# A change to a kernel

A Trainium2 kernel in raw Bass for eight cores. Each change is traced through the code before it is run; then its result is given, and at the end why.

## The inputs

From the reference program:

~~~python
D_MODEL = 1024
BATCH = 32
SEQ = 256
DEPTH = 2
DEC_BATCH = 4
DEC_SEQ = 2048
PAST_LEN = 256
GRID_W = 64
HEAD_DIM = 128
N_Q_HEADS = 4
N_KV_HEADS = 2
Q_PER_KV = N_Q_HEADS // N_KV_HEADS
ATTN_WIDTH = N_Q_HEADS * HEAD_DIM
KV_WIDTH = N_KV_HEADS * HEAD_DIM
WINDOW = 128
BLOCK = 128
ATTN_SCALE = HEAD_DIM ** -0.5
ROPE_BASE = 10000.0
NEG_INF = -1e30
RNN_WIDTH = 512
RNN_BLOCKS = 8
RNN_BLOCK_W = RNN_WIDTH // RNN_BLOCKS
CONV_W = 4
CONV_PAD_LEFT = 2
LRU_C = 8.0
AB_IN_WIDTH = ATTN_WIDTH + 2 * KV_WIDTH + 2 * RNN_WIDTH
AB_SPLITS = (ATTN_WIDTH, ATTN_WIDTH + KV_WIDTH, ATTN_WIDTH + 2 * KV_WIDTH, ATTN_WIDTH + 2 * KV_WIDTH + RNN_WIDTH)
AB_MIX_WIDTH = ATTN_WIDTH + RNN_WIDTH
CHUNK = 128
SGU_WIDTH = D_MODEL
SGU_GROUPS = 8
SGU_GROUP_W = SGU_WIDTH // SGU_GROUPS
N_EXPERTS = 16
EXPERT_FF = 2048
EC_FACTOR = 2
N_EVEN = (DEPTH + 1) // 2
N_ODD = DEPTH // 2
ALPHA = (2 * DEPTH) ** 0.25
BETA = (8 * DEPTH) ** -0.25
LN_EPS = 1e-6
def setup_inputs(seed: int = 0) -> dict:
    key = jax.random.key(seed)
    ks = iter(jax.random.split(key, 64))
    f32 = jnp.float32
    def nrm(shape, std):
        return jax.random.normal(next(ks), shape, f32) * std
    def gain(shape):
        return 1.0 + nrm(shape, 0.02)
    a_init = jax.random.uniform(next(ks), (N_EVEN, 2, RNN_WIDTH), f32, minval=0.9, maxval=0.999) ** (1.0 / LRU_C)
    return {
        "x_prompt": nrm((BATCH, SEQ, D_MODEL), 1.0),
        "x_sample": nrm((DEC_BATCH, DEC_SEQ, D_MODEL), 1.0),
        "cache_k": nrm((DEC_BATCH, N_EVEN, PAST_LEN, N_KV_HEADS, HEAD_DIM), 1.0),
        "cache_v": nrm((DEC_BATCH, N_EVEN, PAST_LEN, N_KV_HEADS, HEAD_DIM), 1.0),
        "state_rglru": nrm((DEC_BATCH, N_EVEN, 2, RNN_WIDTH), 0.5),
        "c": nrm((DEC_BATCH, D_MODEL), 1.0),
        "c_ctx": nrm((D_MODEL,), 1.0),
        "mod_w": nrm((DEPTH, D_MODEL, 6 * D_MODEL), 0.5 * D_MODEL ** -0.5),
        "mod_b": nrm((DEPTH, 6 * D_MODEL), 0.02),
        "ln_mix_g": gain((DEPTH, D_MODEL)),
        "ln_mix_b": nrm((DEPTH, D_MODEL), 0.02),
        "ln_ffn_g": gain((DEPTH, D_MODEL)),
        "ln_ffn_b": nrm((DEPTH, D_MODEL), 0.02),
        "ab_in_w": nrm((N_EVEN, D_MODEL, AB_IN_WIDTH), D_MODEL ** -0.5),
        "attn_sink": nrm((N_EVEN, N_Q_HEADS), 0.5),
        "rnn_conv_w": nrm((N_EVEN, CONV_W, RNN_WIDTH), CONV_W ** -0.5),
        "rnn_conv_b": nrm((N_EVEN, RNN_WIDTH), 0.02),
        "lru_wa": nrm((N_EVEN, 2, RNN_BLOCKS, RNN_BLOCK_W, RNN_BLOCK_W), RNN_BLOCK_W ** -0.5),
        "lru_ba": nrm((N_EVEN, 2, RNN_WIDTH), 0.05),
        "lru_wx": nrm((N_EVEN, 2, RNN_BLOCKS, RNN_BLOCK_W, RNN_BLOCK_W), RNN_BLOCK_W ** -0.5),
        "lru_bx": nrm((N_EVEN, 2, RNN_WIDTH), 0.05),
        "lru_lambda": jnp.log(a_init) - jnp.log1p(-a_init),
        "ab_out_w": nrm((N_EVEN, AB_MIX_WIDTH, D_MODEL), BETA * AB_MIX_WIDTH ** -0.5),
        "sgu_in_w": nrm((N_ODD, D_MODEL, 2 * SGU_WIDTH), D_MODEL ** -0.5),
        "sgu_in_b": nrm((N_ODD, 2 * SGU_WIDTH), 0.02),
        "sgu_ln_g": gain((N_ODD, SGU_WIDTH)),
        "sgu_ln_b": nrm((N_ODD, SGU_WIDTH), 0.02),
        "sgu_spatial_w": nrm((N_ODD, SGU_GROUPS, CHUNK, CHUNK), 0.5 * CHUNK ** -0.5),
        "sgu_spatial_b": 1.0 + nrm((N_ODD, SGU_GROUPS, CHUNK), 0.1),
        "sgu_out_w": nrm((N_ODD, SGU_WIDTH, D_MODEL), BETA * SGU_WIDTH ** -0.5),
        "router_w": nrm((DEPTH, D_MODEL, N_EXPERTS), D_MODEL ** -0.5),
        "moe_w1": nrm((DEPTH, N_EXPERTS, D_MODEL, EXPERT_FF), D_MODEL ** -0.5),
        "moe_w3": nrm((DEPTH, N_EXPERTS, D_MODEL, EXPERT_FF), D_MODEL ** -0.5),
        "moe_w2": nrm((DEPTH, N_EXPERTS, EXPERT_FF, D_MODEL), BETA * EXPERT_FF ** -0.5),
    }
~~~

## The kernel

This version passes the check below. Parts that the changes do not touch are left out, as marked.

~~~python
import numpy as np
from contextlib import ExitStack
import concourse.bass as bass
import concourse.mybir as mybir
from concourse.bass_utils import run_bass_kernel_spmd
F32 = mybir.dt.float32
BF16 = mybir.dt.bfloat16
# ... lines 8 to 13 stand in the diff
NT = 16
KC = 8
# ... lines 16 to 19 left out
NE = 16
GRP = 2
NIT = NT * 2
VR = {}
# ... lines 24 to 30 stand in the diff
RR = {}
for _l in range(2):
# ... lines 33 to 39 left out
class Region:
    def __init__(self, nc, base, size):
        self.nc, self.base, self.size, self.top = nc, base, size, 0
    def alloc(self, name, shape, dt):
        off = (self.top + 63) // 64 * 64
        n = int(np.prod(shape[1:]))
        nb = n * (2 if dt == BF16 else 4)
        assert off + nb <= self.size, f"{name}: {off + nb} > {self.size}"
        self.top = off + nb
        t = self.nc.alloc_sbuf_tensor_at(name, [shape[0], n], dt, offset=self.base + off)
        ap = t[:, :]
        if len(shape) == 3:
            ap = ap.rearrange("p (a b) -> p a b", b=shape[2])
        elif len(shape) == 4:
            ap = ap.rearrange("p (a b c) -> p a b c", b=shape[2], c=shape[3])
        return ap
    def sub(self, size):
# ... lines 57 to 60 left out
class Count:
    def __init__(self, sem):
        self.sem, self.n = sem, 0
    def up(self):
        self.n += 1
        return 1
class Piece:
    def __init__(self, src, shape, slot, nth):
        self.src, self.shape, self.slot, self.nth = src, shape, slot, nth
def build_program():
    nc = bass.Bass("TRN2", target_bir_lowering=False)
    def din(name, shape):
        return nc.dram_tensor(name, list(shape), F32, kind="ExternalInput").ap()
    x_in = din("x_in", [T, D])
    vecs = din("vecs", [NV, 128])
    rowsrc = din("rowsrc", [NR, D])
# ... lines 77 to 82 stand in the diff
    ab_out_w = din("ab_out_w", [D, D])
    bd_d = din("bd", [16, 128, 128])
    sgu_in_w = din("sgu_in_w", [D, 2 * D])
# ... lines 86 to 95 left out
    with es:
        base = (int(nc.sbuf_base) + 63) // 64 * 64
        A = Region(nc, base, int(nc.sbuf_usable_end) - base)
        ps = [es.enter_context(nc.psum_tensor(f"ps{i}", [P, 512], F32))[:, :] for i in range(8)]
        def sem(name):
            return es.enter_context(nc.semaphore(name))
        identf = A.alloc('identf', [P, 128], F32)
# ... lines 103 to 110 stand in the diff
        modc = A.alloc('modc', [P, 2, 16], F32)
        esink = A.alloc('esink', [P, 4], F32)
        nsp = A.alloc('nsp', [P, 8], F32)
        rw = A.alloc('rw', [P, 2, 8, 16], BF16)
        R1 = A.sub(NT * D * 4)
        xres = Region(nc, R1.base, R1.size).alloc('xres', [P, NT, D], F32)
# ... lines 117 to 123 left out
        P4 = A.sub((A.size - A.top - 64) // 64 * 64)
        def over(region):
            return Region(nc, region.base + (region.top + 63) // 64 * 64, region.size - (region.top + 63) // 64 * 64)
# ... lines 127 to 133 stand in the diff
        pieces = {}
        held = [0] * 6
        def piece(tag, W2d, c0, ncols, slot):
# ... lines 137 to 211 left out
        vec_ld, rw_ld, const_ok, vec_tr, vec_ok, sc_ok = (sem(n) for n in ('vec_ld', 'rw_ld', 'const_ok', 'vec_tr', 'vec_ok', 'sc_ok'))
# ... lines 213 to 215 left out
        row_add = sem('row_add')
        vst = over(R1).alloc('vst', [NV, 128], F32)
        rows_at = {}
# ... lines 219 to 255 left out
        def dve_row(e, dv, l, i, dst, key, nth, plus1=False):
# ... lines 257 to 317 left out
        ln_var, ln_std, ln_nrm, ln_xn, ln_g, ln_b = (sem(f'ln_{k}') for k in ('var', 'std', 'nrm', 'xn', 'g', 'b'))
        class LN:
            def __init__(self, nth, nth_b=0):
                self.at, self.at_b = NT * nth, NT * nth_b
        def dve_ln(e, dv, L, tc, st, xn, lng):
            s = st[:, 16 * (tc % 2):16 * (tc % 2) + 16]
            e.bn_stats(out=s[:, 0:6], in_=xres[:, tc, 0:512]).then_inc(dv.sem, dv.up())
            e.bn_stats(out=s[:, 6:12], in_=xres[:, tc, 512:1024]).then_inc(dv.sem, dv.up())
            e.wait_ge(dv.sem, dv.n)
            e.bn_aggr(out=s[:, 12:14], in_=s[:, 0:12]).then_inc(ln_var, 1)
            e.wait_ge(ln_std, L.at + tc + 1)
            e.reciprocal(out=s[:, 14:15], in_=s[:, 14:15]).then_inc(dv.sem, dv.up())
            e.wait_ge(dv.sem, dv.n)
            e.tensor_scalar(out=s[:, 15:16], in0=s[:, 12:13], scalar1=s[:, 14:15], scalar2=-1.0, op0=ALU.mult,
                            op1=ALU.mult).then_inc(ln_nrm, 1)
            e.wait_ge(ln_xn, L.at + tc + 1)
            e.tensor_tensor(out=xn, in0=xn, in1=lng, op=ALU.mult).then_inc(ln_g, 1)
        def act_ln(e, L, tc, st, xn, src):
            s = st[:, 16 * (tc % 2):16 * (tc % 2) + 16]
            e.wait_ge(ln_var, L.at + tc + 1)
            e.activation(out=s[:, 14:15], in_=s[:, 13:14], func=AF.Sqrt, bias=LN_EPS, scale=1.0).then_inc(ln_std, 1)
            e.wait_ge(ln_nrm, L.at + tc + 1)
            if tc >= 2:
                e.wait_ge(ln_b, L.at_b + tc - 1)
            e.activation(out=xn, in_=src, func=AF.Identity, bias=s[:, 15:16], scale=s[:, 14:15]).then_inc(ln_xn, 1)
        ep = {}
        for l in range(2):
            ep[l] = {k: sem(f'ep{l}_{k}') for k in ('mm', 'gm', 'sum')}
# ... lines 346 to 362 left out
        def dve_epilogue(e, dv, l, rows):
            q = ep[l]
            for tc in range(NT):
                if l == 0:
                    e.wait_ge(xres_ld[tc % 4], 16 * (tc // 4 + 1))
                for dh in range(2):
                    i = tc * 2 + dh
                    e.wait_ge(q['mm'], i + 1)
                    e.tensor_tensor(out=tmpg[dh], in0=ps[4 + i % 4], in1=rows['g2'][:, dh * 512:(dh + 1) * 512],
                                    op=ALU.mult).then_inc(q['gm'], 1)
                    xs = xres[:, tc, dh * 512:(dh + 1) * 512]
                    e.wait_ge(q['gm'], i + 1)
                    e.scalar_tensor_tensor(out=xs, in0=xs, scalar=ALPHA, in1=tmpg[dh], op0=ALU.mult,
                                           op1=ALU.add).then_inc(q['sum'], 1)
                e.wait_ge(q['sum'], 2 * tc + 2)
                dve_ln(e, dv, q['ln'], tc, stt_, xnb[tc % 2], rows['lng'])
        def pool_epilogue(e, gp, l, rows):
            L = ep[l]['ln']
            for tc in range(NT):
                xn = xnb[tc % 2]
                e.wait_ge(ln_g, L.at + tc + 1)
                e.tensor_tensor(out=xres[:, tc, :], in0=xn, in1=rows['lnb'], op=ALU.add).then_inc(gp.sem, gp.up())
                e.wait_ge(gp.sem, gp.n)
                e.tensor_tensor(out=xn, in0=xres[:, tc, :], in1=rows['s4p'], op=ALU.mult).then_inc(gp.sem, gp.up())
                e.wait_ge(gp.sem, gp.n)
                e.tensor_tensor(out=xm_tok[:, tc, :], in0=xn, in1=rows['s3'], op=ALU.add).then_inc(ln_b, 1)
        m_r = Region(nc, P4.base, P4.size)
# ... lines 390 to 426 stand in the diff
            pe_cols(e, 0)
            e.wait_ge(cols_ok, 1)
# ... lines 429 to 440 left out
            it = 0
# ... lines 442 to 604 left out
            for half in range(2):
                e.drain().then_inc(w_used[wv[half].slot], 1)
            meet(e, 'pe')
            for i in (2, 3, 4):
                pe_row(e, 1, i)
            pe_epilogue(e, 1, [uT[:, kc, :] for kc in range(8)])
# ... lines 611 to 675 stand in the diff
                for fg in range(4):
                    p1, p3, p2 = (pieces[f'{nm}_{l}_{e_}_{fg}'] for nm in ('w1', 'w3', 'w2'))
# ... lines 678 to 689 stand in the diff
                        if fc == 3:
                            mm.then_inc(w_used[p1.slot], 1)
                        if fc == 0:
                            e.wait_ge(*wfull(p3))
# ... lines 694 to 720 stand in the diff
            meet(e, 'pe')
            meet(e, 'pe')
        def act_prog(e):
            ac = Count(sa)
            e.wait_ge(vec_ok, 1)
            e.activation(out=sc, in_=vcol('c', 0, 8), func=AF.Silu).then_inc(sc_ok, 1)
            e.activation(out=esink, in_=vcol('sink', 0, 4), func=AF.Exp).then_inc(ac.sem, ac.up())
            e.activation(out=nsp, in_=vcol('lam', 0, 8), func=AF.Exp, scale=-1.0).then_inc(ac.sem, ac.up())
            e.wait_ge(ac.sem, ac.n)
            e.activation(out=nsp, in_=nsp, func=AF.Ln, bias=1.0).then_inc(ac.sem, ac.up())
# ... lines 731 to 795 left out
            for i in range(32):
                e.wait_ge(u_mm, i + 1)
                e.activation(out=uT[:, i // 4, (i % 4) * 512:(i % 4 + 1) * 512], in_=ps[i % 4], func=AF.Gelu_apprx_tanh,
                             bias=vcol('sgub_u', i // 4)).then_inc(u_ev, 1)
# ... lines 800 to 809 left out
            for tc in range(NT):
                act_ln(e, ep[1]['ln'], tc, stt_, xnb[tc % 2], xres[:, tc, :])
# ... lines 812 to 843 stand in the diff
            e.wait_ge(sc_ok, 1)
            e.tensor_copy(out=scB, in_=sc.unsqueeze(2).to_broadcast([P, 8, 128])).then_inc(dv.sem, dv.up())
            e.wait_ge(sa, 3)
            e.tensor_scalar(out=nsp, in0=nsp, scalar1=-8.0, scalar2=None, op0=ALU.mult).then_inc(dv.sem, dv.up())
# ... lines 848 to 854 left out
            for it in range(24):
                tg, i2 = it % 4, it % 2
                if it >= 2:
                    e.wait_ge(rope_add, it - 1)
                e.wait_ge(qk_mm, 2 * it + 1)
                e.tensor_tensor(out=t1[i2], in0=ps[0], in1=ropeC[:, tg * 512:(tg + 1) * 512], op=ALU.mult).then_inc(rope_mul, 1)
# ... lines 861 to 897 left out
            for c in range(4):
# ... lines 899 to 903 left out
                for i in range(1, 4):
                    ins = e.scalar_tensor_tensor(out=xc, in0=xrp[:, :, i:i + 256], scalar=vcol('convw', i * 4 + c), in1=xc, op0=ALU.mult, op1=ALU.add)
# ... lines 906 to 945 left out
            for tc in range(NT + 1):
# ... lines 947 to 966 left out
                if tc >= 1:
                    tb = tc - 1
                    i2 = tb % 2
                    for hh in range(2):
                        e.wait_ge(sx_mm, 2 * tb + hh + 1)
                        e.tensor_tensor(out=mxs[i2][:, hh * 512:(hh + 1) * 512], in0=ps[2 + hh + 2 * i2], in1=spb[:, hh * 512:(hh + 1) * 512],
                                        op=ALU.add).then_inc(sx_add, 1)
# ... lines 974 to 977 left out
                    e.tensor_tensor(out=ug, in0=ug, in1=mxs[i2].rearrange("p (g q) -> p g q", q=128), op=ALU.mult).then_inc(dv.sem, dv.up())
# ... lines 979 to 985 left out
            dve_epilogue(e, dv, 1, rows1)
# ... lines 987 to 1057 stand in the diff
                    slot = (e_ % GRP) * 4 + fg
                    if grp >= 1:
# ... lines 1060 to 1080 stand in the diff
                    scatter_add(NE // GRP - 1, tc - 1)
            scatter_add(NE // GRP - 1, NT - 1)
# ... lines 1083 to 1095 stand in the diff
                e.dma_start(out=rw[:, l], in_=router_w[l].rearrange("(kc p) n -> p kc n", p=128)).then_inc(rw_ld, 16)
            meet(e, 'pool')
# ... lines 1098 to 1101 left out
            for it in range(24):
                i2, tg = it % 2, it % 4
                dst = qT[:, it // 4, tg * 512:(tg + 1) * 512] if it < 16 else kT[:, it // 4 - 4, tg * 512:(tg + 1) * 512]
                e.wait_ge(rope_mul, 2 * it + 2)
                e.tensor_tensor(out=dst, in0=t1[i2], in1=t2[i2], op=ALU.add).then_inc(rope_add, 1)
# ... lines 1107 to 1115 left out
            for c in range(4):
# ... lines 1117 to 1123 left out
                e.tensor_scalar(out=xc, in0=xrp[:, :, 0:256], scalar1=vcol('convw', c), scalar2=vcol('convb', c), op0=ALU.mult,
                                op1=ALU.add).then_inc(cv_0, 1)
                for dr in range(2):
                    e.wait_ge(gt_ev, 16 * c + 8 * dr + 8)
                    e.tensor_tensor(out=i_t[dr], in0=i_t[dr], in1=xc2, op=ALU.mult).then_inc(r_ix, 1)
                e.wait_ge(r_cp, 2 * c + 2)
                e.tensor_tensor(out=hs[0], in0=hs[0], in1=hs[1], op=ALU.add).then_inc(r_sum, 1)
            meet(e, 'pool')
            issue(e, 'modr0_5_1')
            for k in ('s3', 's4p'):
# ... lines 1134 to 1140 stand in the diff
                i2 = tc % 2
                e.wait_ge(ln_g, sln.at + tc + 1)
# ... lines 1143 to 1146 left out
                e.tensor_tensor(out=vnb[i2], in0=vt[i2], in1=lb, op=ALU.add).then_inc(svn, 1)
            meet(e, 'pool')
# ... lines 1149 to 1170 stand in the diff
            meet(e, 'pool')
        def sp_prog(e):
# ... lines 1173 to 1181 left out
            e.dma_start(out=ropeC, in_=rope_d[:, 0:T]).then_inc(rope_ld, 16)
            e.dma_start(out=ropeS, in_=rope_d[:, T:2 * T]).then_inc(rope_ld, 16)
# ... lines 1184 to 1197 left out
            for tc in range(NT):
                e.dma_start(out=xres[:, tc, :], in_=x_in[tc * 128:(tc + 1) * 128, :]).then_inc(xres_ld[tc % 4], 16)
# ... lines 1200 to 1206 left out
            for nm, key in (('modb1_2', 'g2'), ('modb1_3', 's3'), ('modb1_4', 's4p'), ('ln_mix_g1', 'lng'), ('ln_mix_b1', 'lnb')):
                sp_row(e, nm, key, rows1[key])
# ... lines 1209 to 1222 stand in the diff
        l1 = Region(nc, P4.base, P4.size)
        uT = l1.alloc('uT', [P, 8, T], BF16)
        B2u = Region(nc, B2.base, B2.size)
        vb, lg, lb, spb = (B2u.alloc(f'row1_{n}', [P, D], F32) for n in ('vb', 'lg', 'lb', 'spb'))
# ... lines 1227 to 1258 left out
        for gi, wsrc in enumerate((wa, wx)):
# ... lines 1260 to 1282 left out
    return np.ascontiguousarray(np.concatenate([C, Ss], axis=1).astype(np.float32))
# ... lines 1284 to 1295 left out
def _prep_core(inp, core):
    f = lambda k: np.asarray(inp[k], dtype=np.float32)
    is_s = core < 4
# ... lines 1299 to 1306 left out
    def put(name, arr):
        b, n = VR[name]
        V[b:b + n] = np.asarray(arr, np.float32).reshape(n, 128)
# ... lines 1310 to 1318 left out
    put('lam', f("lru_lambda")[0])
    put('h0', f("state_rglru")[core, 0] if is_s else np.zeros((2, 512), np.float32))
    put('sgub_u', f("sgu_in_b")[0, 0:1024])
# ... lines 1322 to 1330 stand in the diff
    for l in range(2):
        for i in range(2, 6):
# ... lines 1333 to 1358 left out
    for core in range(8):
# ... lines 1360 to 1371 left out
~~~

## The check

Each version is built for the chip and then run in the instruction-level simulator with its race detector on. The run must end, and the outputs must be finite and agree with the reference within bounds. A version can fail by a data race, a semaphore race, a deadlock, NaN or inf, wrong values, a read of memory that it has not written, or a refusal by the build. The simulator fills memory that was never written with NaN and refuses most reads of bytes that still belong to an earlier tile. The race detector takes semaphore waits and drains, with what follows from them, as order. Queue order serves between TensorE's matmuls and transposes, except in the row-tile case below; on another engine it does not order a compute instruction's write after an earlier compute instruction's read, whatever the distance. It also counts as data races, when nothing orders them, two engines on one PSUM bank and 32-partition quadrant, reads included; two matmuls from different row tiles of one tiling mode into one bank and quadrant; and two Pool instructions in which different Q7 cores both read or both write the same 16 partitions, the cores being counted from each operand's start partition. A wait on an engine's compute instruction covers its earlier compute instructions. Most reads of SBUF or PSUM bytes last written under another tensor's name are refused, padding included.

## Change 1, to the kernel above

~~~diff
--- before.py
+++ after.py
@@ -8,6 +8,7 @@
 U32 = mybir.dt.uint32
 AF = mybir.ActivationFunctionType
 ALU = mybir.AluOpType
+AX = mybir.AxisListType
 P = 128
 T = 2048
 D = 1024
@@ -24,7 +25,7 @@
 NV = 0
 for _n, _k in ([('c', 8)] + [(f'modb{l}_{i}', 8) for l in range(2) for i in range(2)]
                + [('convw', 16), ('convb', 4), ('ba', 8), ('bx', 8), ('lam', 8), ('h0', 8), ('sgub_u', 8),
-                  ('flags', 4), ('sink', 4)]):
+                  ('flags', 4), ('sink', 4), ('route', 2)]):
     VR[_n] = (NV, _k)
     NV += _k
 assert NV <= 128
@@ -77,6 +78,7 @@
     kctx_d = din("kctxT", [128, 512])
     vctx_d = din("vctx", [128, 512])
     mask_d = din("maskLR", [128, 16 * 2 * 128])
+    group_d = din("groups", [128, 2 * 128])
     rope_d = din("rope", [128, 2 * T])
     mod_w = din("mod_w", [2, D, 6 * D])
     w_in = din("w_in", [D, 2816])
@@ -103,8 +105,12 @@
         identb = A.alloc('identb', [P, 128], BF16)
         onesb = A.alloc('onesb', [P, 128], BF16)
         onesf = A.alloc('onesf', [P, 128], F32)
-        iota128 = A.alloc('iota128', [P, 128], F32)
-        tcol = A.alloc('tcol', [P, 16], F32)
+        iota128 = A.alloc('iota128', [P, 128], BF16)
+        iota256 = A.alloc('iota256', [P, 256], BF16)
+        ones256 = A.alloc('ones256', [P, 256], BF16)
+        grp_same = A.alloc('grp_same', [P, 128], BF16)
+        grp_before = A.alloc('grp_before', [P, 128], BF16)
+        bits = A.alloc('bits', [P, 45], U32)
         Vc = A.alloc('Vc', [P, NV], F32)
         sc = A.alloc('sc', [P, 8], BF16)
         scB = A.alloc('scB', [P, 8, 128], BF16)
@@ -127,7 +133,8 @@
         def vcol(name, j=0, n=1):
             b = VR[name][0] + j
             return Vc[:, b:b + n]
-        carry, ctxb, fS, fP = (vcol('flags', j) for j in range(4))
+        carry, ctxb = (vcol('flags', j) for j in range(2))
+        kcap, slot0 = vcol('route', 0), vcol('route', 1)
         def wslot(p):
             ap = slots[p.slot][:, 0:p.shape[1] * p.shape[2]]
             return ap.rearrange("p (a b) -> p a b", b=p.shape[2])
@@ -390,37 +397,47 @@
         g5 = m_r.alloc('g5', [P, D], F32)
         flng = m_r.alloc('ffn_lng', [P, D], F32)
         flnb = m_r.alloc('ffn_lnb', [P, D], F32)
+        gT = m_r.alloc('gT', [P, 2, NE], F32)
         idxT = m_r.alloc('idxT', [P, 2, NE], F32)
-        gT = m_r.alloc('gT', [P, 2, NE], F32)
-        idxf = m_r.alloc('idxf', [NE, 256], F32)
+        pos = m_r.alloc('pos', [P, 2, 128], F32)
+        tokv = m_r.alloc('tokv', [P, 2, 128, 5], BF16)
         rt_r, ex_r, fl_r = over(m_r), over(m_r), over(m_r)
         xmT = [rt_r.alloc(f'xmT{i}', [P, 8, 128], BF16) for i in range(2)]
-        aff = rt_r.alloc('aff', [NE, T], F32)
-        wS = rt_r.alloc('wS', [NE, T], F32)
-        wPp = rt_r.alloc('wP', [NE, T], F32)
-        idxS, gS, idxP, gP, gf, offr = (rt_r.alloc(n, [NE, 256], F32) for n in ('idxS', 'gS', 'idxP', 'gP', 'gf', 'offr'))
-        mi = rt_r.alloc('mi', [NE, 8], U32)
+        lgs = rt_r.alloc('lgs', [P, 16, NE], F32)
+        lmax, lsum = (rt_r.alloc(n, [P, 16], F32) for n in ('lmax', 'lsum'))
+        aff = rt_r.alloc('aff', [P, 2, 8, NE], F32)
+        rest = rt_r.alloc('rest', [P, 2, 128], F32)
+        affT = rt_r.alloc('affT', [P, 256], F32)
+        hit = rt_r.alloc('hit', [P, 3, 256], BF16)
+        cand = rt_r.alloc('cand', [P, 4], F32)
+        pick = rt_r.alloc('pick', [P, 4], F32)
+        cnt = rt_r.alloc('cnt', [P, 4], BF16)
+        above, tie, rank, taken, place = (rt_r.alloc(n, [P, 256], F32) for n in ('above', 'tie', 'rank', 'taken', 'place'))
+        few = rt_r.alloc('few', [P, 4], F32)
+        fewb = rt_r.alloc('fewb', [P, 4], BF16)
         yg = [ex_r.alloc(f'yg{i}', [P, GRP, 2, D], BF16) for i in range(2)]
         sel = ex_r.alloc('sel', [P, NT, 256], BF16)
         xgT = [ex_r.alloc(f'xgT{i}', [P, 8, 256], BF16) for i in range(2)]
         hid = [ex_r.alloc(f'hid{i}', [P, 4, 256], BF16) for i in range(2)]
         s1 = [ex_r.alloc(f'silu{i}', [P, 256], F32) for i in range(2)]
         selT = [ex_r.alloc(f'selT{i}', [P, GRP * 2, 128], BF16) for i in range(2)]
-        rhe = ex_r.alloc('rhe', [NE, 256], F32)
         fst = fl_r.alloc('ffn_st', [P, 32], F32)
         fxn = [fl_r.alloc(f'ffn_xn{i}', [P, D], F32) for i in range(2)]
-        MO = []
-        for l in range(2):
-            q = {k: sem(f'm{l}_{k}') for k in ('tr', 'xt', 'lg', 'exp', 'rsum', 'rrec', 'affn', 'wp', 'fin', 'itr',
-                                               'rhe', 'bc', 'selb', 'gat', 'gev', 'hmm', 'silu', 'hid', 'stb', 'smm', 'sadd', 'ymm', 'yev')}
-            q['ln'] = LN(3 * l + 1, 2 * l + 1)
-            MO.append(q)
+        per = {'tr': NT, 'xt': NT, 'lg': NT, 'sub': 1, 'exp': 1, 'affn': 2, 'atr': 2, 'cnt': 45, 'tot': 15, 'tie': 2, 'toff': 1, 'tkn': 1,
+               'soff': 1, 'slot': 1, 'str': 1, 'split': 6, 'gi': NE, 'gie': 2 * NE, 'selb': NT * NE, 'gat': KC * NE, 'gev': KC * NE,
+               'hmm': 16 * NE, 'silu': 16 * NE, 'hid': 16 * NE, 'stb': NT * NE // GRP, 'smm': 2 * NT * NE // GRP,
+               'sadd': 2 * NT * NE // GRP, 'ymm': 3 * NE, 'yev': 4 * NE}
+        msem = {k: sem(f'moe_{k}') for k in per}
+        ffn_ln = [LN(1, 1), LN(4, 3)]
+        def moe_at(l):
+            return lambda k, n: (msem[k], l * per[k] + n)
         def psb(i):
             return ps[i].bitcast(BF16)
         NB = NT // (GRP * 4)
+        NCONST = 6 + 45
         def pe_prog(e):
             e.wait_ge(vec_ld, 16)
-            e.wait_ge(const_ok, 6)
+            e.wait_ge(const_ok, NCONST + 1)
             e.transpose(ps[0][:, 0:NV], vst, identf[0:NV, 0:NV]).then_inc(vec_tr, 1)
             e.wait_ge(sc_ok, 1)
             meet(e, 'pe')
@@ -611,65 +628,73 @@
             meet(e, 'pe')
             pe_moe(e, 1)
         def pe_moe(e, l):
-            q = MO[l]
+            q = moe_at(l)
             pe_row(e, l, 5)
             for tc in range(NT):
-                bt, bl = psb(4 + tc % 2), ps[tc // 4]
+                bt = psb(4 + tc % 2)
                 if tc >= 2:
-                    e.wait_ge(q['xt'], tc - 1)
+                    e.wait_ge(*q('xt', tc - 1))
                 for kc in range(KC):
                     mm = e.transpose(bt[:, kc * 128:(kc + 1) * 128], xm_tok[:, tc, kc * 128:(kc + 1) * 128], identb)
-                mm.then_inc(q['tr'], 1)
-                e.wait_ge(q['xt'], tc + 1)
+                mm.then_inc(msem['tr'], 1)
+                e.wait_ge(*q('xt', tc + 1))
                 if tc == 0:
-                    e.wait_ge(rw_ld, 32)
-                if tc == 4:
-                    e.wait_ge(row_add, rows_at[f'{l}_5'] + 2)
+                    e.wait_ge(rw_ld, 64)
                 for kc in range(KC):
-                    mm = e.matmul(bl[0:NE, (tc % 4) * 128:(tc % 4 + 1) * 128], rw[:, l, kc, :], xmT[tc % 2][:, kc, :],
+                    mm = e.matmul(ps[0][:, tc * NE:(tc + 1) * NE], xmT[tc % 2][:, kc, :], rw[:, l, kc, :],
                                   start=kc == 0, stop=kc == KC - 1)
-                mm.then_inc(q['lg'], 1)
-            for bl in range(4):
-                e.wait_ge(q['exp'], bl + 1)
-                e.matmul(ps[bl][0:NE, :], onesf[0:NE, 0:NE], aff[:, bl * 512:(bl + 1) * 512], start=True, stop=True).then_inc(q['rsum'], 1)
-            e.wait_ge(q['fin'], 2)
-            e.wait_ge(q['rrec'], 4)
-            for jc in range(2):
-                e.transpose(ps[0][:, jc * 16:(jc + 1) * 16], idxf[:, jc * 128:(jc + 1) * 128], identf[0:NE, 0:NE])
-                mm = e.transpose(ps[0][:, 32 + jc * 16:32 + (jc + 1) * 16], gf[:, jc * 128:(jc + 1) * 128], identf[0:NE, 0:NE])
-            mm.then_inc(q['itr'], 1)
+                mm.then_inc(msem['lg'], 1)
+            for h in range(2):
+                e.wait_ge(*q('affn', h + 1))
+                e.transpose(ps[3][:, h * 128:(h + 1) * 128], aff[:, h].rearrange("p s e -> p (s e)"), identf).then_inc(msem['atr'], 1)
+            for it in range(15):
+                e.wait_ge(*q('cnt', 3 * it + 3))
+                e.matmul(ps[6][:, 0:4], grp_same, cnt, start=True, stop=True).then_inc(msem['tot'], 1)
+            e.wait_ge(*q('tie', 2))
+            e.matmul(ps[6][:, 8:9], grp_same, fewb[:, 0:1], start=True, stop=True)
+            e.matmul(ps[6][:, 9:10], grp_before, fewb[:, 1:2], start=True, stop=True).then_inc(msem['toff'], 1)
+            e.wait_ge(*q('tkn', 1))
+            e.matmul(ps[6][:, 16:17], grp_before, fewb[:, 2:3], start=True, stop=True).then_inc(msem['soff'], 1)
+            e.wait_ge(*q('slot', 1))
+            for h in range(2):
+                mm = e.transpose(ps[3][:, 256 + h * 128:256 + (h + 1) * 128], place[:, h * 128:(h + 1) * 128], identf)
+            mm.then_inc(msem['str'], 1)
             meet(e, 'pe')
-            free = {6: (q['itr'], 1), 7: (q['itr'], 1)}
+            free = {6: q('str', 1), 7: q('str', 1)}
             nsc = [0]
             def scatter(grp, tc):
                 i = nsc[0]
                 nsc[0] += 1
-                e.wait_ge(q['stb'], i + 1)
+                e.wait_ge(*q('stb', i + 1))
                 for dh in range(2):
                     e.wait_ge(*free[6 + dh])
                     if tc == 0:
-                        e.wait_ge(q['yev'], 4 * GRP * (grp + 1))
+                        e.wait_ge(*q('yev', 4 * GRP * (grp + 1)))
                     for k in range(GRP * 2):
                         mm = e.matmul(ps[6 + dh], selT[tc % 2][:, k, :], yg[grp % 2][:, k // 2, k % 2, dh * 512:(dh + 1) * 512],
                                       start=k == 0, stop=k == GRP * 2 - 1)
-                    mm.then_inc(q['smm'], 1)
-                    free[6 + dh] = (q['sadd'], 2 * i + dh + 1)
-            def index_row(e_):
-                e.wait_ge(q['rhe'], e_ + 1)
+                    mm.then_inc(msem['smm'], 1)
+                    free[6 + dh] = q('sadd', 2 * i + dh + 1)
+            def slot_values(e_):
                 e.wait_ge(*free[7])
-                e.matmul(ps[7][:, 0:256], onesf[0:NE, :], rhe, start=True, stop=True).then_inc(q['bc'], 1)
-                free[7] = (q['selb'], NT * (e_ + 1))
+                for jc in range(2):
+                    for tc in range(NT):
+                        if jc == 0:
+                            e.wait_ge(*q('selb', NT * e_ + tc + 1))
+                        mm = e.matmul(ps[7][:, jc * 8:jc * 8 + 5], sel[:, tc, jc * 128:(jc + 1) * 128],
+                                      tokv[:, tc % 2, (tc // 2) * NE + e_, :], start=tc == 0, stop=tc == NT - 1)
+                mm.then_inc(msem['gi'], 1)
+                free[7] = q('gie', 2 * (e_ + 1))
             def gather(e_):
                 for dc in range(KC):
                     b = 6 + dc % 2
                     e.wait_ge(*free[b])
                     for tc in range(NT):
-                        if dc == 0:
-                            e.wait_ge(q['selb'], NT * e_ + tc + 1)
                         mm = e.matmul(ps[b][:, 0:256], xm_tok[:, tc, dc * 128:(dc + 1) * 128], sel[:, tc, :], start=tc == 0, stop=tc == NT - 1)
-                    mm.then_inc(q['gat'], 1)
-                    free[b] = (q['gev'], KC * e_ + dc + 1)
-            index_row(0)
+                    mm.then_inc(msem['gat'], 1)
+                    free[b] = q('gev', KC * e_ + dc + 1)
+            e.wait_ge(*q('split', 6))
+            slot_values(0)
             gather(0)
             for e_ in range(NE):
                 grp = e_ // GRP
@@ -678,12 +703,12 @@
                     slot = (e_ % GRP) * 4 + fg
                     e.wait_ge(*wfull(p1))
                     if fg == 0:
-                        e.wait_ge(q['gev'], KC * (e_ + 1))
+                        e.wait_ge(*q('gev', KC * (e_ + 1)))
                     for fc in range(4):
                         i = (4 * e_ + fg) * 4 + fc
                         b = 4 + fc % 2
                         if i >= 2:
-                            e.wait_ge(q['hid'], i - 1)
+                            e.wait_ge(*q('hid', i - 1))
                         for dc in range(KC):
                             mm = e.matmul(ps[b][:, 0:256], wslot(p1)[:, dc, fc * 128:(fc + 1) * 128], xgT[e_ % 2][:, dc, :],
                                           start=dc == 0, stop=dc == KC - 1)
@@ -694,27 +719,26 @@
                         for dc in range(KC):
                             mm = e.matmul(ps[b][:, 256:512], wslot(p3)[:, dc, fc * 128:(fc + 1) * 128], xgT[e_ % 2][:, dc, :],
                                           start=dc == 0, stop=dc == KC - 1)
-                        mm.then_inc(q['hmm'], 1)
+                        mm.then_inc(msem['hmm'], 1)
                     e.wait_ge(*wfull(p2))
                     for jc in range(2):
                         if grp >= 1:
                             scatter(grp - 1, slot * NB + jc)
                         if jc == 0:
-                            e.wait_ge(q['hid'], 4 * (4 * e_ + fg + 1))
+                            e.wait_ge(*q('hid', 4 * (4 * e_ + fg + 1)))
                             if fg == 0 and e_ > 0:
-                                e.wait_ge(q['yev'], 4 * e_)
+                                e.wait_ge(*q('yev', 4 * e_))
                         for dh in range(2):
                             for fc in range(4):
                                 mm = e.matmul(ps[jc * 2 + dh], hid[fg % 2][:, fc, jc * 128:(jc + 1) * 128],
                                               wslot(p2)[:, fc, dh * 512:(dh + 1) * 512],
                                               start=fg == 0 and fc == 0, stop=fg == 3 and fc == 3)
                             if fg == 3 and not (jc == 1 and dh == 1):
-                                mm.then_inc(q['ymm'], 1)
+                                mm.then_inc(msem['ymm'], 1)
                     mm.then_inc(w_used[p2.slot], 1)
                     e.drain().then_inc(w_used[p3.slot], 1)
-                    if e_ + 1 < NE and fg == 1:
-                        index_row(e_ + 1)
                     if e_ + 1 < NE and fg == 2:
+                        slot_values(e_ + 1)
                         gather(e_ + 1)
             for tc in range(NT):
                 scatter(NE // GRP - 1, tc)
@@ -812,32 +836,31 @@
             meet(e, 'act')
             act_moe(e, 1)
         def act_moe(e, l):
-            q = MO[l]
-            for bl in range(4):
-                e.wait_ge(q['lg'], 4 * bl + 4)
-                e.activation(out=aff[:, bl * 512:(bl + 1) * 512], in_=ps[bl][0:NE, :], func=AF.Exp).then_inc(q['exp'], 1)
+            q = moe_at(l)
+            e.wait_ge(*q('sub', 1))
+            e.activation(out=lgs, in_=lgs, func=AF.Exp).then_inc(msem['exp'], 1)
             meet(e, 'act')
             def evict_xg(e_):
                 for dc in range(KC):
-                    e.wait_ge(q['gat'], KC * e_ + dc + 1)
-                    e.activation(out=xgT[e_ % 2][:, dc, :], in_=ps[6 + dc % 2][:, 0:256], func=AF.Copy).then_inc(q['gev'], 1)
+                    e.wait_ge(*q('gat', KC * e_ + dc + 1))
+                    e.activation(out=xgT[e_ % 2][:, dc, :], in_=ps[6 + dc % 2][:, 0:256], func=AF.Copy).then_inc(msem['gev'], 1)
             evict_xg(0)
             for e_ in range(NE):
                 for fg in range(4):
                     for fc in range(4):
-                        e.wait_ge(q['hmm'], (4 * e_ + fg) * 4 + fc + 1)
-                        e.activation(out=s1[fc % 2], in_=ps[4 + fc % 2][:, 0:256], func=AF.Silu).then_inc(q['silu'], 1)
+                        e.wait_ge(*q('hmm', (4 * e_ + fg) * 4 + fc + 1))
+                        e.activation(out=s1[fc % 2], in_=ps[4 + fc % 2][:, 0:256], func=AF.Silu).then_inc(msem['silu'], 1)
                     if e_ + 1 < NE and fg == 2:
                         evict_xg(e_ + 1)
             meet(e, 'act')
             for tc in range(NT):
-                act_ln(e, q['ln'], tc, fst, fxn[tc % 2], xres[:, tc, :])
+                act_ln(e, ffn_ln[l], tc, fst, fxn[tc % 2], xres[:, tc, :])
             meet(e, 'act')
         def dve_prog(e):
             dv = Count(sv)
-            e.wait_ge(const_ok, 5)
+            e.wait_ge(const_ok, NCONST)
             e.tensor_scalar(out=identf, in0=identf, scalar1=0.0, scalar2=None, op0=ALU.is_equal).then_inc(const_ok, 1)
-            e.wait_ge(const_ok, 6)
+            e.wait_ge(const_ok, NCONST + 1)
             e.tensor_copy(out=identb, in_=identf).then_inc(dv.sem, dv.up())
             e.wait_ge(vec_tr, 1)
             e.tensor_copy(out=Vc, in_=ps[0][:, 0:NV]).then_inc(vec_ok, 1)
@@ -987,71 +1010,90 @@
             meet(e, 'dve')
             dve_moe(e, dv, 1)
         def dve_moe(e, dv, l):
-            q = MO[l]
+            q = moe_at(l)
             def step(ins):
                 ins.then_inc(dv.sem, dv.up())
                 e.wait_ge(dv.sem, dv.n)
             dve_row(e, dv, l, 5, g5, 'g5', l + 1)
             for tc in range(NT):
-                e.wait_ge(q['tr'], tc + 1)
+                e.wait_ge(*q('tr', tc + 1))
                 if tc >= 2:
-                    e.wait_ge(q['lg'], tc - 1)
-                e.tensor_copy(out=xmT[tc % 2], in_=psb(4 + tc % 2)[:, 0:1024].rearrange("p (a b) -> p a b", b=128)).then_inc(q['xt'], 1)
-            for bl in range(4):
-                e.wait_ge(q['rsum'], bl + 1)
-                e.reciprocal(out=wS[:, bl * 512:(bl + 1) * 512], in_=ps[bl][0:NE, :]).then_inc(q['rrec'], 1)
-            e.wait_ge(q['rrec'], 4)
-            e.tensor_tensor(out=aff, in0=aff, in1=wS, op=ALU.mult).then_inc(q['affn'], 1)
-            e.wait_ge(q['affn'], 1)
-            step(e.tensor_copy(out=wS, in_=aff))
-            for r in range(32):
-                sl = slice(8 * r, 8 * r + 8)
-                step(e.max(out=gS[:, sl], in_=wS))
-                step(e.max_index(out=mi, in_max=gS[:, sl], in_values=wS))
-                e.tensor_copy(out=idxS[:, sl], in_=mi).then_inc(dv.sem, dv.up())
-                step(e.match_replace(out=wS, in_to_replace=gS[:, sl], in_values=wS, imm_value=0.0))
-            e.wait_ge(q['wp'], 2)
-            for s in range(8):
-                seg = wPp[:, s * 256:(s + 1) * 256]
-                for r in range(4):
-                    sl = slice(32 * s + 8 * r, 32 * s + 8 * r + 8)
-                    step(e.max(out=gP[:, sl], in_=seg))
-                    step(e.max_index(out=mi, in_max=gP[:, sl], in_values=seg))
-                    e.tensor_copy(out=idxP[:, sl], in_=mi).then_inc(dv.sem, dv.up())
-                    step(e.match_replace(out=seg, in_to_replace=gP[:, sl], in_values=seg, imm_value=0.0))
-            step(e.tensor_tensor(out=idxP, in0=idxP, in1=offr, op=ALU.add))
-            e.tensor_scalar(out=idxf, in0=idxS, scalar1=fS[0:NE], scalar2=None, op0=ALU.mult).then_inc(dv.sem, dv.up())
-            step(e.tensor_scalar(out=gf, in0=gS, scalar1=fS[0:NE], scalar2=None, op0=ALU.mult))
-            e.scalar_tensor_tensor(out=idxf, in0=idxP, scalar=fP[0:NE], in1=idxf, op0=ALU.mult, op1=ALU.add).then_inc(q['fin'], 1)
-            e.scalar_tensor_tensor(out=gf, in0=gP, scalar=fP[0:NE], in1=gf, op0=ALU.mult, op1=ALU.add).then_inc(q['fin'], 1)
-            e.wait_ge(q['itr'], 1)
-            e.tensor_copy(out=idxT, in_=ps[0][:, 0:32].rearrange("p (a b) -> p a b", b=16)).then_inc(dv.sem, dv.up())
-            step(e.tensor_copy(out=gT, in_=ps[0][:, 32:64].rearrange("p (a b) -> p a b", b=16)))
+                    e.wait_ge(*q('lg', tc - 1))
+                e.tensor_copy(out=xmT[tc % 2], in_=psb(4 + tc % 2)[:, 0:1024].rearrange("p (a b) -> p a b", b=128)).then_inc(msem['xt'], 1)
+            e.wait_ge(*q('lg', NT))
+            lg_ps = ps[0][:, 0:256].rearrange("p (t e) -> p t e", e=NE)
+            step(e.tensor_reduce(out=lmax, in_=lg_ps, axis=AX.X, op=ALU.max))
+            e.tensor_tensor(out=lgs, in0=lg_ps, in1=lmax.unsqueeze(2).to_broadcast([P, 16, NE]), op=ALU.subtract).then_inc(msem['sub'], 1)
+            e.wait_ge(*q('exp', 1))
+            step(e.tensor_reduce(out=lsum, in_=lgs, axis=AX.X, op=ALU.add))
+            step(e.reciprocal(out=lsum, in_=lsum))
+            for h in range(2):
+                e.tensor_tensor(out=aff[:, h], in0=lgs.rearrange("p (s h) e -> p h s e", h=2)[:, h],
+                                in1=lsum.rearrange("p (s h) -> p h s", h=2)[:, h].unsqueeze(2).to_broadcast([P, 8, NE]),
+                                op=ALU.mult).then_inc(msem['affn'], 1)
+            e.memset(cand, 0.0).then_inc(dv.sem, dv.up())
+            e.memset(cnt, 256.0).then_inc(dv.sem, dv.up())
+            e.wait_ge(*q('atr', 2))
+            step(e.tensor_copy(out=affT, in_=ps[3][:, 0:256]))
+            candu = cand.bitcast(U32)
+            for it in range(15):
+                step(e.tensor_tensor(out=candu[:, 1:4], in0=candu[:, 0:1].to_broadcast([P, 3]), in1=bits[:, 3 * it:3 * it + 3],
+                                     op=ALU.bitwise_or))
+                for j in range(1, 4):
+                    e.tensor_scalar(out=hit[:, j - 1, :], in0=affT, scalar1=cand[:, j:j + 1], scalar2=None, op0=ALU.is_ge, op1=ALU.add,
+                                    accum_out=cnt[:, j:j + 1]).then_inc(msem['cnt'], 1)
+                e.wait_ge(*q('tot', it + 1))
+                step(e.scalar_tensor_tensor(out=pick, in0=ps[6][:, 0:4], scalar=kcap, in1=cand, op0=ALU.is_ge, op1=ALU.mult))
+                step(e.tensor_reduce(out=cand[:, 0:1], in_=pick, axis=AX.X, op=ALU.max))
+            e.tensor_scalar(out=above, in0=affT, scalar1=cand[:, 0:1], scalar2=None, op0=ALU.is_gt, op1=ALU.add,
+                            accum_out=fewb[:, 0:1]).then_inc(msem['tie'], 1)
+            e.tensor_scalar(out=tie, in0=affT, scalar1=cand[:, 0:1], scalar2=None, op0=ALU.is_equal, op1=ALU.add,
+                            accum_out=fewb[:, 1:2]).then_inc(msem['tie'], 1)
+            e.wait_ge(*q('tie', 2))
+            e.tensor_tensor_scan(out=rank, data0=ones256, data1=tie, initial=0.0, op0=ALU.mult, op1=ALU.add).then_inc(dv.sem, dv.up())
+            e.wait_ge(*q('toff', 1))
+            step(e.tensor_copy(out=few[:, 0:2], in_=ps[6][:, 8:10]))
+            step(e.scalar_tensor_tensor(out=few[:, 2:3], in0=kcap, scalar=few[:, 0:1], in1=few[:, 1:2], op0=ALU.subtract, op1=ALU.subtract))
+            step(e.scalar_tensor_tensor(out=rank, in0=rank, scalar=few[:, 2:3], in1=tie, op0=ALU.is_le, op1=ALU.mult))
+            step(e.scalar_tensor_tensor(out=taken, in0=rank, scalar=1.0, in1=above, op0=ALU.mult, op1=ALU.add, accum_out=few[:, 3:4]))
+            e.tensor_copy(out=fewb[:, 2:3], in_=few[:, 3:4]).then_inc(msem['tkn'], 1)
+            step(e.tensor_tensor_scan(out=place, data0=ones256, data1=taken, initial=slot0, op0=ALU.mult, op1=ALU.add))
+            e.wait_ge(*q('soff', 1))
+            e.scalar_tensor_tensor(out=place, in0=place, scalar=ps[6][:, 16:17], in1=taken, op0=ALU.add, op1=ALU.mult).then_inc(msem['slot'], 1)
+            e.wait_ge(*q('str', 1))
+            step(e.tensor_copy(out=pos, in_=ps[3][:, 256:512].rearrange("p (h c) -> p h c", h=2)))
             meet(e, 'dve')
             nb = [0]
             def selT_build(grp, tc):
                 i = nb[0]
                 nb[0] += 1
                 if i >= 2:
-                    e.wait_ge(q['smm'], 2 * i - 2)
+                    e.wait_ge(*q('smm', 2 * i - 2))
+                if tc == 0:
+                    e.wait_ge(*q('gie', 2 * GRP * (grp + 1)))
                 for k in range(GRP * 2):
                     ins = e.tensor_scalar(out=selT[tc % 2][:, k, :], in0=iota128, scalar1=float(128 * tc),
                                           scalar2=idxT[:, k % 2, grp * GRP + k // 2:grp * GRP + k // 2 + 1], op0=ALU.add, op1=ALU.is_equal)
-                ins.then_inc(q['stb'], 1)
+                ins.then_inc(msem['stb'], 1)
             def scatter_add(grp, tc):
                 i = grp * NT + tc
                 for dh in range(2):
                     xs = xres[:, tc, dh * 512:(dh + 1) * 512]
-                    e.wait_ge(q['smm'], 2 * i + dh + 1)
+                    e.wait_ge(*q('smm', 2 * i + dh + 1))
                     e.scalar_tensor_tensor(out=xs, in0=xs, scalar=ALPHA if grp == 0 else 1.0, in1=ps[6 + dh], op0=ALU.mult,
-                                           op1=ALU.add).then_inc(q['sadd'], 1)
+                                           op1=ALU.add).then_inc(msem['sadd'], 1)
             def sel_build(e_):
-                e.tensor_scalar(out=rhe, in0=idxf, scalar1=identf[0:NE, e_:e_ + 1], scalar2=None, op0=ALU.mult).then_inc(q['rhe'], 1)
-                e.wait_ge(q['bc'], e_ + 1)
                 for tc in range(NT):
-                    e.tensor_scalar(out=sel[:, tc, :], in0=ps[7][:, 0:256], scalar1=tcol[:, tc:tc + 1], scalar2=None,
-                                    op0=ALU.is_equal).then_inc(q['selb'], 1)
+                    c = (tc // 2) * NE + e_
+                    e.tensor_scalar(out=sel[:, tc, :], in0=iota256, scalar1=pos[:, tc % 2, c:c + 1], scalar2=None,
+                                    op0=ALU.is_equal).then_inc(msem['selb'], 1)
+            def slot_values(e_):
+                e.wait_ge(*q('gi', e_ + 1))
+                v = ps[7][:, 0:16].rearrange("p (j c) -> p j c", c=8)
+                e.tensor_reduce(out=gT[:, :, e_], in_=v[:, :, 0:3], axis=AX.X, op=ALU.add).then_inc(msem['gie'], 1)
+                e.tensor_reduce(out=idxT[:, :, e_], in_=v[:, :, 3:5], axis=AX.X, op=ALU.add).then_inc(msem['gie'], 1)
             sel_build(0)
+            slot_values(0)
             for e_ in range(NE):
                 grp = e_ // GRP
                 for fg in range(4):
@@ -1060,21 +1102,23 @@
                         for i2 in range(NB):
                             selT_build(grp - 1, slot * NB + i2)
                     for fc in range(4):
-                        e.wait_ge(q['silu'], (4 * e_ + fg) * 4 + fc + 1)
-                        e.tensor_tensor(out=hid[fg % 2][:, fc, :], in0=s1[fc % 2], in1=ps[4 + fc % 2][:, 256:512], op=ALU.mult).then_inc(q['hid'], 1)
+                        e.wait_ge(*q('silu', (4 * e_ + fg) * 4 + fc + 1))
+                        e.tensor_tensor(out=hid[fg % 2][:, fc, :], in0=s1[fc % 2], in1=ps[4 + fc % 2][:, 256:512], op=ALU.mult).then_inc(msem['hid'], 1)
                     for jc in range(2):
                         if grp >= 1:
                             scatter_add(grp - 1, slot * NB + jc)
                     if e_ + 1 < NE and fg == 1:
                         sel_build(e_ + 1)
-                e.wait_ge(q['ymm'], 3 * (e_ + 1))
+                    if e_ + 1 < NE and fg == 2:
+                        slot_values(e_ + 1)
+                e.wait_ge(*q('ymm', 3 * (e_ + 1)))
                 for jc in range(2):
                     for dh in range(2):
                         if jc == 1 and dh == 1:
                             e.wait_ge(*wused(pieces[f'w2_{l}_{e_}_3']))
                         e.scalar_tensor_tensor(out=yg[grp % 2][:, e_ % GRP, jc, dh * 512:(dh + 1) * 512], in0=ps[jc * 2 + dh],
                                                scalar=gT[:, jc, e_:e_ + 1], in1=g5[:, dh * 512:(dh + 1) * 512], op0=ALU.mult,
-                                               op1=ALU.mult).then_inc(q['yev'], 1)
+                                               op1=ALU.mult).then_inc(msem['yev'], 1)
             for tc in range(NT):
                 selT_build(NE // GRP - 1, tc)
                 if tc >= 1:
@@ -1083,13 +1127,19 @@
             meet(e, 'dve')
             e.wait_ge(row_ld['fg'], 16 * (l + 1))
             for tc in range(NT):
-                dve_ln(e, dv, q['ln'], tc, fst, fxn[tc % 2], flng)
+                dve_ln(e, dv, ffn_ln[l], tc, fst, fxn[tc % 2], flng)
             meet(e, 'dve')
         def pool_prog(e):
             gp = Count(sg)
             e.iota(iota128, [[1, 128]], base=0, channel_multiplier=0, allow_small_or_imprecise_dtypes=True).then_inc(const_ok, 1)
             e.iota(identf, [[1, 128]], base=0, channel_multiplier=-1, allow_small_or_imprecise_dtypes=True).then_inc(const_ok, 1)
-            e.iota(tcol, [[128, 16]], base=0, channel_multiplier=1, allow_small_or_imprecise_dtypes=True).then_inc(const_ok, 1)
+            e.iota(iota256, [[1, 256]], base=1, channel_multiplier=0, allow_small_or_imprecise_dtypes=True).then_inc(const_ok, 1)
+            e.memset(ones256, 1.0).then_inc(const_ok, 1)
+            for it in range(15):
+                for j in range(3):
+                    e.memset(bits[:, 3 * it + j:3 * it + j + 1], (j + 1) << (28 - 2 * it)).then_inc(const_ok, 1)
+            e.dma_start(out=grp_same, in_=group_d[:, 0:128]).then_inc(rw_ld, 16)
+            e.dma_start(out=grp_before, in_=group_d[:, 128:256]).then_inc(rw_ld, 16)
             e.memset(onesb, 1.0).then_inc(const_ok, 1)
             e.memset(onesf, 1.0).then_inc(const_ok, 1)
             for l in range(2):
@@ -1134,7 +1184,7 @@
                 e.wait_ge(row_ld[k], 16)
             pool_epilogue(e, gp, 0, rows0)
             meet(e, 'pool')
-            pool_moe(e, 0)
+            pool_moe(e, gp, 0)
             e.dma_start(out=spw, in_=spwT_d[:, :].rearrange("p (g q) -> p g q", q=128)).then_inc(spw_ld, 16)
             issue(e, 'w_v1')
             for tc in range(NT):
@@ -1149,22 +1199,35 @@
             issue(e, 'modr1_5_1')
             pool_epilogue(e, gp, 1, rows1)
             meet(e, 'pool')
-            pool_moe(e, 1)
-        def pool_moe(e, l):
-            q = MO[l]
+            pool_moe(e, gp, 1)
+        def pool_moe(e, gp, l):
+            q = moe_at(l)
             last = order.index(f'w2_{l}_{NE - 1}_3')
             ahead = order.index(f'w1_{l}_0_0') + 5
             issue(e, order[ahead])
-            e.wait_ge(q['affn'], 1)
-            e.tensor_copy(out=wPp, in_=aff).then_inc(q['wp'], 1)
-            e.iota(offr, [[256, 8], [0, 32]], base=0, channel_multiplier=0, allow_small_or_imprecise_dtypes=True).then_inc(q['wp'], 1)
+            e.iota(tokv[:, :, :, 3], [[0, 256]], base=0, channel_multiplier=1, allow_small_or_imprecise_dtypes=True).then_inc(msem['split'], 1)
+            for h in range(2):
+                e.iota(tokv[:, h, :, 4].rearrange("p (s e) -> p s e", e=NE), [[256, 8], [0, NE]], base=128 * h, channel_multiplier=0,
+                       allow_small_or_imprecise_dtypes=True).then_inc(msem['split'], 1)
+            af = aff.rearrange("p h s e -> p h (s e)")
+            for h in range(2):
+                e.wait_ge(*q('affn', h + 1))
+            e.tensor_copy(out=tokv[:, :, :, 0], in_=af).then_inc(msem['split'], 1)
+            e.wait_ge(*q('split', 4))
+            e.tensor_tensor(out=rest, in0=af, in1=tokv[:, :, :, 0], op=ALU.subtract).then_inc(gp.sem, gp.up())
+            e.wait_ge(gp.sem, gp.n)
+            e.tensor_copy(out=tokv[:, :, :, 1], in_=rest).then_inc(msem['split'], 1)
+            e.wait_ge(*q('split', 5))
+            e.tensor_tensor(out=rest, in0=rest, in1=tokv[:, :, :, 1], op=ALU.subtract).then_inc(gp.sem, gp.up())
+            e.wait_ge(gp.sem, gp.n)
+            e.tensor_copy(out=tokv[:, :, :, 2], in_=rest).then_inc(msem['split'], 1)
             meet(e, 'pool')
             issue(e, order[last])
             if l == 0:
                 issue(e, 'modc1_1_1')
             meet(e, 'pool')
             e.wait_ge(row_ld['fb'], 16 * (l + 1))
-            L = q['ln']
+            L = ffn_ln[l]
             for tc in range(NT):
                 e.wait_ge(ln_g, L.at + tc + 1)
                 e.tensor_tensor(out=xres[:, tc, :], in0=fxn[tc % 2], in1=flnb, op=ALU.add).then_inc(ln_b, 1)
@@ -1209,14 +1272,14 @@
             meet(e, 'sp')
             sp_moe(e, 1)
         def sp_moe(e, l):
-            q = MO[l]
+            q = moe_at(l)
             for nm, key, dst in ((f'modb{l}_5', 'g5', g5), (f'ln_ffn_g{l}', 'fg', flng), (f'ln_ffn_b{l}', 'fb', flnb)):
                 sp_row(e, nm, key, dst)
             meet(e, 'sp')
             meet(e, 'sp')
             if l == 1:
                 for tc in range(NT):
-                    e.wait_ge(ln_b, q['ln'].at_b + tc + 1)
+                    e.wait_ge(ln_b, ffn_ln[l].at_b + tc + 1)
                     e.dma_start(out=y_d[tc * 128:(tc + 1) * 128, :], in_=xres[:, tc, :]).then_inc(y_out, 16)
                 e.wait_ge(y_out, 16 * NT)
             meet(e, 'sp')
@@ -1322,9 +1385,11 @@
     fl = np.zeros((4, 128), np.float32)
     fl[0] = 1.0 if is_s else 0.0
     fl[1] = 0.0 if is_s else NEGM
-    fl[2] = 1.0 if is_s else 0.0
-    fl[3] = 0.0 if is_s else 1.0
     put('flags', fl)
+    seg = np.arange(128) // NE
+    put('route', np.stack([np.full(128, 256.0 if is_s else 32.0), np.zeros(128) if is_s else 32.0 * seg]))
+    same = (np.arange(128)[:, None] % NE == np.arange(128)[None, :] % NE) if is_s else np.eye(128, dtype=bool)
+    m["groups"] = np.concatenate([same, same & (seg[:, None] < seg[None, :])], axis=1).astype(np.float32)
     put('sink', np.repeat(f("attn_sink")[0][:, None], 128, axis=1))
     m["vecs"] = V
     Rw = np.zeros((NR, D), np.float32)
~~~

### Trace

1. Hunks in order.
   - Constants: `AX` is added. `route` adds 2 rows to `vecs`. `groups` is a new input.
   - `iota128` becomes BF16, `tcol` goes, and `iota256`, `ones256`, `grp_same`, `grp_before`, `bits` come. `fS`/`fP` become `kcap`/`slot0`.
   - MoE buffers: `idxf`, `rhe`, `wS`, `wPp` and their kin go; `pos`, `tokv`, `lgs`, `affT`, `cand`, `cnt`, `place` and others come.
   - Semaphores: `MO` per layer becomes `msem` with an offset of `l * per[k]`.
   - PE: logits are token-major in ps[0], transposes go to ps[3], counts to ps[6], `slot_values` to ps[7].
   - ACT: one Exp. DVE: a threshold search in place of max rounds. Pool: constants, group DMAs, `tokv`. Host: `route`, `groups`.

2. Do the start counts agree? Pool increments `const_ok` for `iota128`, `identf`, `iota256`, `ones256` (4), for `bits` 15*3 = 45, and for `onesb`, `onesf` (2), which is 51 = `NCONST`. DVE waits for 51 and adds one; PE waits for 52. `rw_ld` takes two router loads and two group loads, 64, which PE awaits before its first logit matmul; that covers `grp_same` and `grp_before`. The F32 to BF16 cast DMAs are issued from GpSimd, the queue the Trainium skill requires for casts (DMA page).

3. Rows in `vecs`: 8 + 32 + 16 + 4 + 8*5 + 4 + 4 = 108, plus 2 is 110, at most 128. `put('route', ...)` stacks two rows of 128, so `kcap` and `slot0` are per-partition columns. Partition c = 16s+e, and `seg = c // 16` gives s.

4. Logits. With `xmT[tc % 2]` stationary, the output is [128 tokens, 16] at columns 16*tc of ps[0]; tc = 15 ends at column 256. Each start clears bits, not data, and each group has finished before the next one starts. The removed `row_add` wait guarded ps[1]. Can `pe_row` banks still be in use when ps[3] or ps[6] is written? PE waits `affn` and `cnt`, DVE increments that follow `dve_row`, so its reads are covered.

5. Softmax. `lmax` is stepped; `sub` releases ACT's in-place Exp; `exp` releases DVE; `lsum` and its reciprocal are stepped. `aff[:, h]` takes tc = 2s+h from `lgs`. The PE transposes give `affT[16s+e, 128h+p]`, token 256s+128h+p, in order within a segment.

6. Search. `bits` at it = 0 are 1<<28, 2<<28, 3<<28; at it = 14 they are 1, 2, 3. Thirty bits reach 0x3FFFFFFF, above 1.0 = 0x3F800000, and each value is exact in fp32.
   - Trip 0: the `cand` and `cnt` memsets are covered by the `affT` step. Three counts bring `cnt` to 3, PE waits 3 and sets `tot` 1; `pick` and `cand[:, 0:1]` are stepped.
   - Trip 7: `cnt` reaches 24, `tot` 8.
   - Trip 14: 45 and 15, equal to `per`. Layer 1 starts at 45 and 15.
   - Rewriting `cnt` and `hit` comes after `tot`, which PE posts after `cnt`. ps[6] is rewritten only after counts that follow the `pick` read.

7. Is BF16 enough for counts? A partition holds 256 elements, and integers to 256 are exact in BF16; PE sums to 2048 in fp32. `cnt[:, 0]` stays 256, enough to keep the old candidate. Could the builder refuse `accum_out=cnt[:, j:j + 1]` or `accum_out=fewb[:, 0:1]` as low-precision accumulation? Whether a permission is entered in the left-out lines 86 to 95 is not visible, and no printed line refuses it. This remains an open risk, not a finding.

8. Ties and slots. `tie` reaching 2 releases PE; column 8 holds all above, column 9 the earlier ties. The scan over `ones256` and `tie` is a running sum. `few[:, 2:3]` = kcap − above − earlier ties; ranks within it are kept, lowest token first. `taken` is summed into F32 and copied to `fewb[:, 2:3]`. `place` = slot0 + running count + offset, from 1 to 256, or 0 when not taken. On a prompt core `grp_before` is zero and slots run 32s+1 to 32s+32. The PSUM scalar `ps[6][:, 16:17]` sits beside two SBUF tensors; the Trainium skill says pointer scalars do not count toward the single PSUM tensor input (PSUM page).

9. `pos` and `sel`. `place` is transposed to ps[3] columns 256 to 511 after `slot`, and `pos` is copied and stepped before the meeting. `sel` compares `iota256` (1 to 256, exact in BF16) with `pos[:, tc % 2, (tc // 2) * NE + e_]`, the same column order as `affT`.

10. `tokv`. Pool posts 1 + 2 iotas and a copy (4), then residual copies 5 and 6; each residual waits on its producer. PE waits `split` 6. Column 3 is p, column 4 is 256s+128h, at most 1920 = 15*128, exact. Three BF16 parts rebuild the gate. Could the early iotas overwrite P4 bytes still in use? They come after `meet`. The body of `meet` is left out, but it likely carries the completions of the earlier users of P4 to Pool. `rest`, too, is last read before a meeting.

11. `slot_values` and ps[7]. Each jc group runs 16 matmuls into columns jc*8 to jc*8+4; the second start leaves the first group's data. DVE reads only columns 0:3 and 3:5 of each. PE's next use of the bank waits `gie` 2(e+1).
   - e = 0: DVE builds `sel`, PE reads it, DVE reduces, PE gathers.
   - e = 7: `sel_build(8)` at fg 1 follows a `silu` wait, whose `hmm` is after `gather(7)`, so old `sel` reads are complete. At fg 2 PE's two scatters precede `slot_values(8)`; DVE's two `scatter_add` calls also precede its reduction. No cycle.
   - e = 15: nothing is built ahead; `gi` totals 16 and `gie` 32.

12. Are `gT` and `idxT` ordered on DVE? `selT_build` at tc = 0 waits `gie` 2*GRP*(grp+1). For `gT`, PE's gather at dc = 1 waits `gie`, its later `hmm` leads to `silu`, and DVE waits `silu` and then `ymm`. Both chains close.

13. Remaining places. `stb` 8*16 = 128, `smm` and `sadd` 256, `yev` 64 match `per`. LN offsets (1,1) and (4,3) equal 3l+1 and 2l+1. MoE persistent space grows by about 2.5 KiB and the constants by about 1.4 KiB, while routing buffers shrink; P4's total cannot be formed.

14. Weighing: no ordering or arithmetic fault follows from the printed lines. The riskiest new access is the `sel` rewrite under the PE's readers, closed by `e.wait_ge(*q('silu', ...))`. What remains is the builder's view of BF16 accumulator outputs and unseen space. The forecast is a pass.

Verdict before the run: it passes the check (chance of passing: 75 in 100).

### Result

The version passed the check. It also gave the right result on a Trainium2 chip.

## Why change 1 passed

A near version failed with a data race:

~~~text
RaceCondition: Single-core race (core 0)
WRITE(hit_132) without proper synchronization with prior op WRITE(hit_132) which is DVE instruction #525, but this WRITE is only synchronized with DVE instructions through #524.
Prior Instruction I-28643 : DVE TensorScalarPtr out=[dt.bfloat16@hit_132_set:[[256, 128], [1, 256]], dt.bfloat16@cnt_135_set+1:[[4, 128], [1, 1]]] in=[dt.float32@affT_131_set:[[256, 128], [1, 256]], dt.float32@cand_133_set+1:[[4, 128], [1, 1]]] op0=AluOpType.is_ge reverse0=False op1=AluOpType.add reverse1=False apply_transpose=False is_tensor_scalar_addr=False is_scalar_tensor_tensor=False is_tensor_tensor_scan=False negate_second_output=False  update:S[moe_cnt]++1
[cut]
~~~

From that version to this one:

~~~diff
--- before.py
+++ after.py
@@ -409,5 +409,5 @@
         rest = rt_r.alloc('rest', [P, 2, 128], F32)
         affT = rt_r.alloc('affT', [P, 256], F32)
-        hit = rt_r.alloc('hit', [P, 256], BF16)
+        hit = rt_r.alloc('hit', [P, 3, 256], BF16)
         cand = rt_r.alloc('cand', [P, 4], F32)
         pick = rt_r.alloc('pick', [P, 4], F32)
@@ -1041,5 +1041,5 @@
                                      op=ALU.bitwise_or))
                 for j in range(1, 4):
-                    e.tensor_scalar(out=hit, in0=affT, scalar1=cand[:, j:j + 1], scalar2=None, op0=ALU.is_ge, op1=ALU.add,
+                    e.tensor_scalar(out=hit[:, j - 1, :], in0=affT, scalar1=cand[:, j:j + 1], scalar2=None, op0=ALU.is_ge, op1=ALU.add,
                                     accum_out=cnt[:, j:j + 1]).then_inc(msem['cnt'], 1)
                 e.wait_ge(*q('tot', it + 1))
~~~

The place most easily broken is the inner loop over `j in range(1, 4)`: three DVE `tensor_scalar` instructions run with no wait between them. Here each writes its own slice, `out=hit[:, j - 1, :]`, of `hit` `[P, 3, 256]`, and its own accumulator column, `cnt[:, j:j + 1]`, so no byte is written twice within a trip.

Across trips the order is explicit. Each instruction increments `msem['cnt']`. PE waits `q('cnt', 3 * it + 3)` and its matmul increments `msem['tot']`. DVE then waits `q('tot', it + 1)` before the next trip rewrites the slices and columns.

The near version had one `hit` `[P, 256]` and `out=hit` for every `j`. The message reports a write of `hit` against a prior DVE write, #525, synchronized only through #524. The prior operands start at `cnt_135_set+1` and `cand_133_set+1`, so it is the `j` = 1 count. The later write is cut off; it is likely `j` = 2 of the same trip.

The deciding rule comes from the message: to the race detector, DVE queue order alone does not order two writes to the same bytes. No printed line reads `hit`; its counts leave through `cnt`. Whether the near version would give wrong numbers on a chip is not run.

The trace in hindsight. The forecast was right. Step 9 has one slip of words: `(tc // 2) * NE + e_` is 16s+e, the column order of `aff` and the partition order of `affT`, whose columns are 128h+p. Step 6 comes closest to the deciding place: "Rewriting `cnt` and `hit` comes after `tot`" is true and closes reuse across trips. It never asks whether the three unwaited writes within one trip share bytes, which is what the near version got wrong. Step 14 ranks the `sel` rewrite first instead.

The result settles two open doubts: the builder accepts the BF16 `accum_out` operands (step 7), and the kernel fits in space (step 13). Step 10 leans on the left-out body of `meet`, and step 4 on the left-out row code.

To carry over. When a loop issues several VectorE instructions with no wait between them, check every output, including a full-size one kept only for its `accum_out`, for bytes shared between iterations as well as between trips.
